# A change to a kernel

A Trainium2 kernel in Tile. Each change is traced through the code before it is run; then its result is given, and at the end why.

## The reference

~~~python
import math
import jax, jax.numpy as jnp
from jax import lax
import numpy as np
D_MODEL = 2048
BATCH = 1
SEQ = 256
DEPTH = 1
LRU_WIDTH = D_MODEL
LRU_HEADS = 16
LRU_HEAD_DIM = LRU_WIDTH // LRU_HEADS
CONV_W = 4
LRU_C = 8.0
HEAD_DIM = 128
N_Q_HEADS = 16
N_KV_HEADS = 4
GQA_GROUP = N_Q_HEADS // N_KV_HEADS
WINDOW = 128
ATTN_WIDTH = N_Q_HEADS * HEAD_DIM
KV_WIDTH = N_KV_HEADS * HEAD_DIM
N_BRANCHES = 2
C_IN = 2 * LRU_WIDTH + ATTN_WIDTH + 2 * KV_WIDTH + N_BRANCHES * D_MODEL
SPLITS = tuple(np.cumsum([LRU_WIDTH, LRU_WIDTH, ATTN_WIDTH, KV_WIDTH, KV_WIDTH]).tolist())
FFN_HIDDEN = int(math.ceil(8 * D_MODEL / 3 / 256) * 256)
N_MOD = 6
EPS = 1e-6
kernel_name = "hybrid_rglru_swa_sink_adaln_block"
def rms_norm(x, g):
    xf = x.astype(jnp.float32)
    inv = lax.rsqrt(jnp.mean(xf * xf, axis=-1, keepdims=True) + EPS)
    return (xf * inv).astype(x.dtype) * g
def modulate(h, shift, scale):
    return h * (1 + scale) + shift
def causal_depthwise_conv(u, w, b):
    S = u.shape[1]
    up = jnp.pad(u, ((0, 0), (CONV_W - 1, 0), (0, 0)))
    out = b
    for k in range(CONV_W):
        out = out + up[:, k:k + S, :] * w[k]
    return out
def rg_lru(u, wa, ba, wx, bx, lam):
    B, S, C = u.shape
    uh = u.reshape(B, S, LRU_HEADS, LRU_HEAD_DIM)
    r = jax.nn.sigmoid(jnp.einsum('bshi,hij->bshj', uh, wa).reshape(B, S, C) + ba)
    i = jax.nn.sigmoid(jnp.einsum('bshi,hij->bshj', uh, wx).reshape(B, S, C) + bx)
    log_a = -LRU_C * r.astype(jnp.float32) * jax.nn.softplus(-lam.astype(jnp.float32))
    a = jnp.exp(log_a)
    beta = jnp.sqrt(-jnp.expm1(2.0 * log_a))
    inp = beta * (i * u).astype(jnp.float32)
    def combine(left, right):
        a1, b1 = left
        a2, b2 = right
        return a1 * a2, a2 * b1 + b2
    _, h = lax.associative_scan(combine, (a, inp), axis=1)
    return h.astype(u.dtype)
def sliding_window_attention(q, k, v, sinks):
    B, S = q.shape[0], q.shape[1]
    nb = S // WINDOW
    qb = q.reshape(B, nb, WINDOW, N_KV_HEADS, GQA_GROUP, HEAD_DIM)
    kb = k.reshape(B, nb, WINDOW, N_KV_HEADS, HEAD_DIM)
    vb = v.reshape(B, nb, WINDOW, N_KV_HEADS, HEAD_DIM)
    pad = ((0, 0), (1, 0), (0, 0), (0, 0), (0, 0))
    kw = jnp.concatenate([jnp.pad(kb, pad)[:, :-1], kb], axis=2)
    vw = jnp.concatenate([jnp.pad(vb, pad)[:, :-1], vb], axis=2)
    s = jnp.einsum('bnqhgd,bnkhd->bnhgqk', qb, kw).astype(jnp.float32) * (HEAD_DIM ** -0.5)
    qi = jnp.arange(WINDOW)[:, None]
    kk = jnp.arange(2 * WINDOW)[None, :]
    band = (kk > qi) & (kk <= qi + WINDOW)
    blk = jnp.arange(nb)[:, None, None]
    valid = band[None] & (blk * WINDOW + kk[None] - WINDOW >= 0)
    s = jnp.where(valid[None, :, None, None], s, -jnp.inf)
    sink = sinks.astype(jnp.float32).reshape(N_KV_HEADS, GQA_GROUP)[None, None, :, :, None, None]
    m = jnp.maximum(jnp.max(s, axis=-1, keepdims=True), sink)
    p = jnp.exp(s - m)
    denom = jnp.sum(p, axis=-1, keepdims=True) + jnp.exp(sink - m)
    p = (p / denom).astype(v.dtype)
    o = jnp.einsum('bnhgqk,bnkhd->bnqhgd', p, vw)
    return o.reshape(B, S, ATTN_WIDTH)
def setup_inputs(seed: int = 0) -> dict:
    key = jax.random.key(seed)
    ks = jax.random.split(key, 24)
    f32 = jnp.float32
    def nrm(k, shape, scale):
        return jax.random.normal(k, shape, f32) * scale
    a0 = jax.random.uniform(ks[11], (DEPTH, LRU_WIDTH), f32, 0.9, 0.999)
    p0 = a0 ** (1.0 / LRU_C)
    lru_lambda = jnp.log(p0) - jnp.log1p(-p0)
    return {
        "x": nrm(ks[0], (BATCH, SEQ, D_MODEL), 1.0),
        "c": nrm(ks[1], (BATCH, D_MODEL), 1.0),
        "ada_w": nrm(ks[2], (DEPTH, D_MODEL, N_MOD * D_MODEL), D_MODEL ** -0.5),
        "ada_b": nrm(ks[3], (DEPTH, N_MOD * D_MODEL), 0.01),
        "norm1_g": 1.0 + nrm(ks[4], (DEPTH, D_MODEL), 0.02),
        "w_in": nrm(ks[5], (DEPTH, D_MODEL, C_IN), D_MODEL ** -0.5),
        "b_in": nrm(ks[6], (DEPTH, C_IN), 0.01),
        "conv_w": nrm(ks[7], (DEPTH, CONV_W, LRU_WIDTH), CONV_W ** -0.5),
        "conv_b": nrm(ks[8], (DEPTH, LRU_WIDTH), 0.01),
        "lru_wa": nrm(ks[9], (DEPTH, LRU_HEADS, LRU_HEAD_DIM, LRU_HEAD_DIM), LRU_HEAD_DIM ** -0.5),
        "lru_ba": nrm(ks[10], (DEPTH, LRU_WIDTH), 0.01),
        "lru_wx": nrm(ks[12], (DEPTH, LRU_HEADS, LRU_HEAD_DIM, LRU_HEAD_DIM), LRU_HEAD_DIM ** -0.5),
        "lru_bx": nrm(ks[13], (DEPTH, LRU_WIDTH), 0.01),
        "lru_lambda": lru_lambda,
        "sinks": nrm(ks[14], (DEPTH, N_Q_HEADS), 0.5),
        "w_lru_out": nrm(ks[15], (DEPTH, LRU_WIDTH, D_MODEL), LRU_WIDTH ** -0.5),
        "w_attn_out": nrm(ks[16], (DEPTH, ATTN_WIDTH, D_MODEL), ATTN_WIDTH ** -0.5),
        "w_o": nrm(ks[17], (DEPTH, D_MODEL, D_MODEL), D_MODEL ** -0.5),
        "norm2_g": 1.0 + nrm(ks[18], (DEPTH, D_MODEL), 0.02),
        "w_ffn_in": nrm(ks[19], (DEPTH, D_MODEL, 2 * FFN_HIDDEN), D_MODEL ** -0.5),
        "w_ffn_out": nrm(ks[20], (DEPTH, FFN_HIDDEN, D_MODEL), FFN_HIDDEN ** -0.5),
        "final_g": 1.0 + nrm(ks[21], (D_MODEL,), 0.02),
    }
def reference(x, c, ada_w, ada_b, norm1_g, w_in, b_in, conv_w, conv_b, lru_wa, lru_ba,
              lru_wx, lru_bx, lru_lambda, sinks, w_lru_out, w_attn_out, w_o, norm2_g,
              w_ffn_in, w_ffn_out, final_g):
    B, S, _ = x.shape
    c_act = jax.nn.silu(c)
    for l in range(DEPTH):
        mod = (c_act @ ada_w[l] + ada_b[l])[:, None, :]
        sh1, sc1, g1, sh2, sc2, g2 = jnp.split(mod, N_MOD, axis=-1)
        h = modulate(rms_norm(x, norm1_g[l]), sh1, sc1)
        proj = h @ w_in[l] + b_in[l]
        u, lru_gate, q, k, v, mix_gates = jnp.split(proj, SPLITS, axis=-1)
        u = causal_depthwise_conv(u, conv_w[l], conv_b[l])
        y_lru = rg_lru(u, lru_wa[l], lru_ba[l], lru_wx[l], lru_bx[l], lru_lambda[l])
        y_lru = y_lru * jax.nn.gelu(lru_gate, approximate=True)
        y_attn = sliding_window_attention(
            q.reshape(B, S, N_Q_HEADS, HEAD_DIM),
            k.reshape(B, S, N_KV_HEADS, HEAD_DIM),
            v.reshape(B, S, N_KV_HEADS, HEAD_DIM),
            sinks[l])
        gate_lru, gate_attn = jnp.split(jax.nn.sigmoid(mix_gates), N_BRANCHES, axis=-1)
        merged = gate_lru * (y_lru @ w_lru_out[l]) + gate_attn * (y_attn @ w_attn_out[l])
        x = x + g1 * (merged @ w_o[l])
        h2 = modulate(rms_norm(x, norm2_g[l]), sh2, sc2)
        gate, up = jnp.split(h2 @ w_ffn_in[l], 2, axis=-1)
        x = x + g2 * ((jax.nn.silu(gate) * up) @ w_ffn_out[l])
    return rms_norm(x, final_g)
_drawn_inputs = setup_inputs
def setup_inputs(seed=0):
    import zlib
    import numpy as np
    out = dict(_drawn_inputs(seed))
    spreads = {}
    factors = {'ada_b': 2.782,
     'norm1_g': 4.259,
     'b_in': 4.816,
     'conv_b': 5.821,
     'lru_ba': 40.35,
     'lru_bx': 27.97,
     'sinks': 7.97,
     'norm2_g': 4.583,
     'final_g': 7.701}
    for name, (base, spread) in spreads.items():
        noise = np.random.default_rng([zlib.crc32(name.encode()), seed]).standard_normal(out[name].shape)
        drawn = base * np.exp(spread * noise) if base else spread * noise
        out[name] = __import__('jax').numpy.asarray(drawn.astype(out[name].dtype))
    for name, factor in factors.items():
        out[name] = (out[name] * factor).astype(out[name].dtype)
    return out
~~~

## The kernel

This version passes the check below. Parts that the changes do not touch are left out, as marked.

~~~python
import math
from contextlib import ExitStack
import concourse.bass as bass
import concourse.tile as tile
from concourse import mybir
from concourse.masks import make_identity
from concourse._compat import with_exitstack
F32 = mybir.dt.float32
F32R = mybir.dt.float32r
AF = mybir.ActivationFunctionType
ALU = mybir.AluOpType
AX = mybir.AxisListType
PSUM = bass.MemoryType.PSUM
P = 128
D = 2048
S = 256
NK = D // P
HID = 5632
NH = HID // P
EPS = 1e-6
NEG = -1.0e30
QK = 128 ** -0.5
CH = 1024
V_C, V_N1, V_N2 = 0, 16, 32
V_BIN = 48
V_CW = V_BIN + 88
V_CB = V_CW + 64
V_BA, V_BX, V_LAM = V_CB + 16, V_CB + 32, V_CB + 48
V_ADA = V_CB + 64
V_SINK = V_ADA + 96
NV = V_SINK + 16
SL_U, SL_LG, SL_Q, SL_K, SL_V, SL_GL, SL_GA = 0, 4, 8, 12, 13, 14, 18
ADA_T = (0, 1, 2, 3, 4)
PIECES = ((0, 3), (3, 7), (7, 11), (11, 16))
AHEAD, N_HI, N_LO, N_ADA, N_B4 = 6, 4, 3, 2, 23
SLACK = 1.5
T_PE, T_DVE, T_ACT, T_DMA = 2.62 / 1024, 1.13 / 1024, 0.95 / 1024, 1.46 / 1024
@with_exitstack
def hybrid_layer(
    ctx: ExitStack, tc, vecs, x_t, c_row, ada_t, ada_g, w_in, bv_row, lru_w, w_lru, w_att, w_o,
    w_f1, w_f2a, w_f2b, w_f2c, fg_row, out,
):
    nc = tc.nc
    ctx.enter_context(tc.manual_schedule())
    const = ctx.enter_context(tc.tile_pool(name="const", bufs=1))
    wp = ctx.enter_context(tc.tile_pool(name="wp", bufs=1))
    hp = ctx.enter_context(tc.tile_pool(name="hp", bufs=2))
    bp = ctx.enter_context(tc.tile_pool(name="bp", bufs=N_B4))
    ap_ = ctx.enter_context(tc.tile_pool(name="ap", bufs=1))
    sp = ctx.enter_context(tc.tile_pool(name="sp", bufs=2))
    ps_w = ctx.enter_context(tc.tile_pool(name="ps_w", bufs=4, space=PSUM))
    ps_m = ctx.enter_context(tc.tile_pool(name="ps_m", bufs=4, space=PSUM))
    dp = ctx.enter_context(tc.tile_pool(name="dp", bufs=1, space=bass.MemoryType.DRAM))
    used = {"b4": 0, "m": 0}
    room = {"b4": N_B4 - 1, "m": 4}
    def free(b4=0, m=0):
        used["b4"] -= b4
        used["m"] -= m
    def b4(name, dt=F32, shape=(4, S)):
        used["b4"] += 1
        return bp.tile([P, *shape], dt, tag="b4", name=name)
    def wtile(name):
        return ps_w.tile([P, 2, S], F32, tag="w", name=name)
    def mtile(name):
        used["m"] += 1
        return ps_m.tile([P, 512], F32, tag="m", name=name)
    def f32(ap):
        return ap.bitcast(F32)
    def rows(t):
        return slice(t * P, (t + 1) * P)
    c_ = [b4(f"c{i}", F32, (CH,)) for i in range(2)]
    for i in range(2):
        nc.sync.dma_start(c_[i][0:1, :], c_row[:, i * CH:(i + 1) * CH])
    vec = const.tile([P, NV], F32, name="vec")
    nc.sync.dma_start(vec, vecs)
    def load_x(name):
        ts = []
        for q in range(4):
            t = b4(f"{name}{q}")
            nc.sync.dma_start(t, x_t[:, 4 * q:4 * q + 4, :])
            ts.append(t)
        return ts
    xT = load_x("xT")
    ones = const.tile([P, P], F32, name="ones")
    nc.vector.memset(ones, 1.0)
    cact = const.tile([P, NK], F32, name="cact")
    nc.scalar.activation(cact, vec[:, V_C:V_C + NK], AF.Silu)
    crow = ap_.tile([P, D], F32, tag="pal", name="crow")
    for i in range(4):
        ps = mtile(f"c_ps{i}")
        nc.tensor.matmul(
            ps, lhsT=ones[0:1, :], rhs=c_[i // 2][0:1, (i % 2) * 512:(i % 2 + 1) * 512], start=True, stop=True
        )
        nc.scalar.activation(crow[:, i * 512:(i + 1) * 512], ps, AF.Silu)
    free(b4=2, m=4)
    ident = const.tile([P, P], F32, name="ident")
    make_identity(nc, ident)
    mask = const.tile([P, 256], F32, name="mask")
    nc.vector.memset(mask, 0.0)
    nc.gpsimd.affine_select(
        out=mask[:, 0:P], in_=mask[:, 0:P], compare_op=ALU.is_gt, fill=NEG, base=0,
# ... lines 102 to 107 left out
    eps_t = const.tile([P, 1], F32, name="eps_t")
    nc.vector.memset(eps_t, EPS)
    clock = {"pe": 0.0, "dve": 0.0, "act": 0.0, "dma": 0.0}
    def charge(dve=0.0, act=0.0):
        clock["dve"] = max(clock["dve"], clock["pe"]) + dve
        clock["act"] = max(clock["act"], clock["pe"]) + act
    def load_time(cols):
        clock["dma"] = max(clock["dma"], clock["pe"]) + cols * T_DMA
        return clock["dma"] + 2
    posts = []
    sides = []
    def run_posts():
        for g in list(posts):
            try:
                charge(*next(g))
            except StopIteration:
                posts.remove(g)
    class Side:
        def __init__(self, gen, most=1):
            self.gen, self.most = gen, most
            self.cost = next(gen)
        def fits(self):
            c = self.cost
            return all(n == 0 or used[k] + n <= room[k] for k, n in zip(("b4", "m"), c[2:4])) and (len(c) < 5 or c[4]())
        def advance(self, force=False):
            if self.cost is None or not (force or self.fits()):
                return False
            charge(*self.cost[:2])
            self.cost = next(self.gen, None)
            return True
        def finish(self):
            while self.cost is not None:
                if not self.advance():
                    clock["pe"] += 1
    def run_sides(end):
        for s in sides:
            for _ in range(s.most):
                if s.cost is None:
                    break
                if max(clock["dve"], clock["pe"]) + s.cost[0] > end + SLACK:
                    if s.fits():
                        return
                    break
                if max(clock["act"], clock["pe"]) + s.cost[1] > end + SLACK or not s.advance():
                    break
    items = []
    live = {}
    at = {"load": 0, "hi": 0, "lo": 0}
    def do_load(i):
        src, cols = items[i][0], items[i][1]
        raw = wp.tile([P, CH], F32, tag="raw", name=f"raw{i}", bufs=AHEAD - 1)
        nc.sync.dma_start(raw[:, :cols], src)
        live[i] = [raw, None, None, load_time(cols)]
    def do_hi(i):
        cols, keep = items[i][1], items[i][4]
        if keep:
            hi = b4(f"hi{i}", F32R, (CH,))
        else:
            hi = wp.tile([P, CH], F32R, tag="hi", name=f"hi{i}", bufs=N_HI)
        nc.scalar.copy(hi[:, :cols], live[i][0][:, :cols])
        clock["act"] = max(clock["act"], live[i][3])
        charge(0, cols * T_ACT)
        live[i][1], live[i][3] = hi, clock["act"]
    def do_lo(i):
        cols, keep = items[i][1], items[i][4]
        if keep:
            lo = b4(f"lo{i}", F32R, (CH,))
        else:
            lo = wp.tile([P, CH], F32R, tag="lo", name=f"lo{i}", bufs=N_LO)
        raw, hi = live[i][0], live[i][1]
        nc.vector.tensor_tensor(lo[:, :cols], raw[:, :cols], f32(hi[:, :cols]), op=ALU.subtract)
        clock["dve"] = max(clock["dve"], live[i][3])
        charge(cols * T_DVE, 0)
        live[i][2], live[i][3] = lo, clock["dve"]
        live[i][0] = None
    def upto(what, fn, n):
        while at[what] < min(n, len(items)):
            fn(at[what])
            at[what] += 1
    def step(i):
        _, cols, mm, post, _, weight = items[i]
        run_posts()
        upto("load", do_load, i + AHEAD)
        upto("hi", do_hi, i + N_HI)
        upto("lo", do_lo, i + N_LO)
        _, hi, lo, t = live.pop(i)
        clock["pe"] = max(clock["pe"], t)
        end = clock["pe"] + cols * T_PE * weight
        mm(hi, lo)
        run_sides(end)
        clock["pe"] = end
        if post is not None:
            posts.append(post())
    def mm3(ps, l, r, start, stop):
        (lh, ll), (rh, rl) = l, r
        nc.tensor.matmul(ps, lhsT=lh, rhs=rh, start=start, stop=False, skip_group_check=True)
        nc.tensor.matmul(ps, lhsT=lh, rhs=rl, start=False, stop=False, skip_group_check=True)
        nc.tensor.matmul(ps, lhsT=ll, rhs=rh, start=False, stop=stop, skip_group_check=True)
    def add_slab(slab, name, act, k0, k1, post, in_rows=False, before=None):
        banks = []
        def products(a, b):
            def go(hi, lo):
                if a == k0:
                    if before is not None:
                        before()
                    banks.extend(wtile(f"{name}_{k0}_{i}") for i in range(2))
                for kt in range(a, b):
                    first, last = kt == k0, kt == k1 - 1
                    ah, al = act(kt)
                    c0 = (kt - a) * 512
                    if in_rows:
                        w = (hi[:, c0:c0 + 512], lo[:, c0:c0 + 512])
                        for t in range(2):
                            mm3(
                                banks[t].rearrange("p j n -> p (j n)"), (ah[:, rows(t)], al[:, rows(t)]), w, first, last
                            )
                    else:
                        for f in range(4):
                            cs = slice(c0 + f * P, c0 + (f + 1) * P)
                            mm3(
                                banks[f // 2][:, f % 2, :], (hi[:, cs], lo[:, cs]), (ah, al), first and f % 2 == 0, last
                            )
            return go
        for a in range(k0, k1, 2):
            b = min(a + 2, k1)
            items.append((
                slab[:, a * 512:b * 512], (b - a) * 512, products(a, b), (lambda: post(banks)) if b == k1 else None,
                False, 1,
            ))
    modc = const.tile([P, 6, NK], F32, name="modc")
    def ada_cols(todo, first=()):
        got = {}
        def fetch(i):
            if i < len(first):
                raws = first[i]
            elif i < len(todo):
                raw = wp.tile([P, D], F32, tag="araw", name=f"aw{todo[i][0]}_{todo[i][1]}", bufs=N_ADA)
                nc.sync.dma_start(raw, ada_t[ADA_T.index(todo[i][0]), todo[i][1]])
                raws = [raw]
            else:
                return
            got[i] = raws, load_time(D)
        yield 0, 0
        for i in range(N_ADA - 1):
            fetch(i)
        for i, (m, kt) in enumerate(todo):
            yield D * T_DVE + 0.1, 0, 0, 0, lambda: got[i][1] < clock["pe"] + 1.5
            fetch(i + N_ADA - 1)
            raws = got.pop(i)[0]
            v = V_ADA + m * NK + kt
            start, dst = vec[:, v:v + 1], modc[:, m, kt:kt + 1]
            n = D // len(raws)
            for j, r in enumerate(raws):
                nc.vector.tensor_tensor_reduce(
                    out=r, in0=r, in1=crow[:, j * n:(j + 1) * n], op0=ALU.mult, op1=ALU.add, scale=1.0,
                    scalar=start, accum_out=dst,
                )
                start = dst
            if m in (1, 4):
                g = (V_N1 if m == 1 else V_N2) + kt
                nc.vector.scalar_tensor_tensor(dst, dst, 1.0, vec[:, g:g + 1], op0=ALU.add, op1=ALU.mult)
            if m == 0:
                yield from modulated(kt)
    h_hi = hp.tile([P, NK, S], F32R, tag="h", name="h_hi")
    h_lo = hp.tile([P, NK, S], F32R, tag="h", name="h_lo")
    def hact(kt):
        while kt not in h_done:
            if not ada.advance():
                clock["pe"] += 1
        return h_hi[:, kt, :], h_lo[:, kt, :]
    normed = {}
    def x_norm(q, rx):
        nc.vector.tensor_tensor(xT[q], xT[q], rx.unsqueeze(1).broadcast_to([P, 4, S]), op=ALU.mult)
        normed[q] = True
    h_done = set()
    def modulated(kt):
        q = kt // 4
        if q not in normed:
            yield 1.13, 0
            x_norm(q, rx)
        yield 0, 0.9
        tj = sp.tile([P, S], F32, tag="t2", name=f"hx{kt}")
        nc.scalar.activation(
            tj, xT[q][:, kt % 4, :], AF.Identity, bias=modc[:, 0, kt:kt + 1], scale=modc[:, 1, kt:kt + 1],
        )
        nc.scalar.copy(h_hi[:, kt, :], tj)
        yield 0.33, 0
        nc.vector.tensor_tensor(h_lo[:, kt, :], tj, f32(h_hi[:, kt, :]), op=ALU.subtract)
        h_done.add(kt)
        if len(h_done) == NK:
            free(b4=4)
    START = [s + g for g in range(4) for s in (SL_U, SL_LG)] + [SL_K, SL_V] + list(range(SL_Q, SL_Q + 4))
    ready = set()
    acc = {}
    def start_post(i, s):
        def post(banks):
            if i == 0:
                acc[s] = b4(f"acc{s}")
            a = acc[s]
            if i > 0:
                for b in range(2):
                    a2 = a[:, 2 * b:2 * b + 2, :]
                    nc.vector.tensor_tensor(a2, banks[b], a2, op=ALU.add)
                yield 1.2, 0
            elif s == SL_V:
                for b in range(2):
                    nc.vector.tensor_tensor(
                        a[:, 2 * b:2 * b + 2, :], banks[b], bvb.rearrange("p (j n) -> p j n", n=S), op=ALU.add
                    )
                yield 1.2, 0
            else:
                for f in range(4):
                    v = V_BIN + 4 * s + f
                    nc.scalar.activation(a[:, f, :], banks[f // 2][:, f % 2, :], AF.Identity, bias=vec[:, v:v + 1])
                yield 0, 1.6
            if i == 0 and s == SL_V:
                free(b4=1)
            if i == len(PIECES) - 1:
                ready.add(s)
        return post
    def piece_ready(i):
        k0, k1 = PIECES[i]
        def before():
            if i == len(PIECES) - 1:
                sides[:0] = mix
        return before
    for i, (k0, k1) in enumerate(PIECES):
        for s in START:
            add_slab(
                w_in[s], f"wi{s}", hact, k0, k1, start_post(i, s), s == SL_V,
                piece_ready(i) if s == START[0] else None,
            )
    items[1], items[2] = items[2], items[1]
    bcs = {}
    def ada_rows():
        got = []
        def fetch(c):
            if c < NK:
                raw = wp.tile([P, D], F32, tag="araw", name=f"ag{c}", bufs=N_ADA)
                nc.sync.dma_start(raw, ada_g[c])
                got.append((raw, load_time(D)))
        yield 0, 0
        fetch(0)
        pa = ap_.tile([P, D], F32, tag="pal", name="pa")
        for kt in range(NK):
            yield D * T_DVE, 0, 0, 0, lambda: got[kt][1] < clock["pe"] + 1.5
            fetch(kt + 1)
            raw = got[kt][0]
            if kt == 0:
                nc.vector.tensor_scalar(pa, raw, cact[:, 0:1], None, op0=ALU.mult)
            else:
                nc.vector.scalar_tensor_tensor(pa, raw, cact[:, kt:kt + 1], pa, op0=ALU.mult, op1=ALU.add)
        for c in range(4):
            yield 0.6, 0
            b = V_ADA + 5 * NK + 4 * c
            dg = sp.tile([P, 4, P], F32, tag="t2", name=f"dg{c}")
            nc.vector.tensor_tensor(
                dg, ident.unsqueeze(1).broadcast_to([P, 4, P]), vec[:, b:b + 4].unsqueeze(2).broadcast_to([P, 4, P]),
                op=ALU.mult,
            )
            yield 0, 0, 0, 1
            pb = mtile(f"pb{c}")
            cs = slice(c * 512, (c + 1) * 512)
            nc.tensor.matmul(pb, lhsT=ones, rhs=pa[:, cs], start=True, stop=False)
            nc.tensor.matmul(pb, lhsT=ones, rhs=dg.rearrange("p j n -> p (j n)"), start=False, stop=True)
            yield 0, 0.55
            nc.scalar.copy(pa[:, cs], pb)
            free(m=1)
        bcs[5] = pa
    nsp = const.tile([P, NK], F32, name="nsp")
    psp = const.tile([P, NK], F32, name="psp")
    def decay(_):
        lam = vec[:, V_LAM:V_LAM + NK]
        e_ = sp.tile([P, NK], F32, tag="sm", name="e_")
        z_ = sp.tile([P, NK], F32, tag="sm2", name="z_")
        w_ = sp.tile([P, NK], F32, tag="sm3", name="w_")
# ... lines 384 to 386 left out
        yield 0, 1.5
        nc.scalar.activation(z_, z_, AF.Exp, scale=-1.0)
        yield 1, 0
        nc.vector.tensor_scalar(w_, z_, 2.0, None, op0=ALU.add)
        nc.vector.reciprocal(w_, w_)
        nc.vector.tensor_tensor(z_, z_, w_, op=ALU.mult)
        nc.vector.tensor_tensor(w_, z_, z_, op=ALU.mult)
        nc.vector.memset(nsp, 1.0 / 19.0)
        for n in (17, 15, 13, 11, 9, 7, 5, 3, 1):
            if n in (15, 9, 3):
                yield 1, 0
            nc.vector.tensor_tensor(nsp, nsp, w_, op=ALU.mult)
            nc.vector.tensor_scalar(nsp, nsp, 1.0 / n, None, op0=ALU.add)
        yield 1, 0
        nc.vector.tensor_tensor(nsp, nsp, z_, op=ALU.mult)
# ... lines 402 to 407 left out
    def lru(g):
# ... lines 409 to 427 left out
        def sigmoids():
            for ps, dst, i, vb in waiting:
                for j in range(2):
                    h = 4 * g + 2 * i + j
                    nc.scalar.activation(dst[:, 2 * i + j, :], ps[:, j, :], AF.Sigmoid, bias=vec[:, vb + h:vb + h + 1])
            waiting.clear()
            free(m=2)
        for i in range(2):
# ... lines 436 to 438 left out
            for w, dst, vb in ((0, r, V_BA), (1, ig, V_BX)):
                ps = mtile(f"lr{g}{w}{i}").rearrange("p (j n) -> p j n", n=S)
                for j in range(2):
# ... lines 442 to 444 left out
                    )
                waiting.append((ps, dst, i, vb))
        free(b4=1)
        yield 0, 1.4
# ... lines 449 to 470 left out
        free(b4=5)
# ... lines 472 to 476 left out
        free(b4=1)
        y_hi[g], y_lo[g] = yh, yl
    at_hi, at_lo = {}, {}
    def attention(g):
# ... lines 481 to 485 left out
        for blk in range(2):
# ... lines 487 to 509 left out
            mx = sp.tile([P, 4], F32, tag="mx", name=f"mx{g}{blk}")
            nm = sp.tile([P, 4], F32, tag="nm", name=f"nm{g}{blk}")
            den = sp.tile([P, 4], F32, tag="den", name=f"den{g}{blk}")
            es = sp.tile([P, 4], F32, tag="es", name=f"es{g}{blk}")
# ... lines 514 to 535 left out
            for kb in range(blk + 1):
                pT = sp.tile([P, 512], F32, tag="t2", name=f"pT{g}{blk}{kb}")
# ... lines 538 to 551 left out
        free(b4=2)
        at_hi[g], at_lo[g] = oh, ol
    def mixers(todo):
        for f, g in todo:
            yield from f(g)
    gl, ga, m_hi, m_lo = {}, {}, {}, {}
    def gate_post(s, i, to):
        def post(banks):
            dst = b4(f"gate{s}")
            for f in range(4):
                b = V_BIN + 4 * s + f
                nc.scalar.activation(dst[:, f, :], banks[f // 2][:, f % 2, :], AF.Sigmoid, bias=vec[:, b:b + 1])
            to[i] = dst
            yield 0, 1.8
        return post
    def lru_post(s):
        def post(banks):
            if s == 3:
                free(b4=8)
            for i in range(2):
                a2 = gl[s][:, 2 * i:2 * i + 2, :]
                nc.vector.tensor_tensor(a2, banks[i], a2, op=ALU.mult)
            yield 1.2, 0
        return post
# ... lines 576 to 592 left out
    def force(g):
        return any([m.advance() for m in mix])
    def of(his, los, until=None):
        def act(kt):
            g = kt // 4
            while until is not None and g not in los:
                assert until(g), (used, [x.cost for x in mix])
            while until is None and g not in los:
                run_posts()
            return his[kt // 4][:, kt % 4, :], los[kt // 4][:, kt % 4, :]
        return act
# ... lines 604 to 613 left out
    x1d = dp.tile([S, D], F32, name="x1d")
# ... lines 615 to 638 left out
    def x_first():
        ada.finish()
    for s in range(4):
        add_slab(w_o[s], f"wo{s}", mact, 0, NK, o_post(s), before=x_first if s == 3 else None)
    def rows_of(s, t):
        pt = mtile(f"ptx{s}{t}")
        for j in range(4):
            nc.tensor.transpose(pt[:, j * P:(j + 1) * P], x1T[s][:, j, rows(t)], ident)
        return pt
    def rows_out(s, t, pt):
        xr = b4(f"xr{s}{t}", F32, (512,))
        nc.scalar.copy(xr, pt)
        nc.sync.dma_start(x1d[rows(t), s * 512:(s + 1) * 512], xr)
        free(b4=1, m=1)
    h2 = {}
    def second_norm():
# ... lines 655 to 659 left out
        hh = h2["hi"] = hp.tile([P, NK, S], F32R, tag="h", name="h2_hi")
        hl = h2["lo"] = hp.tile([P, NK, S], F32R, tag="h", name="h2_lo")
        ps = mtile("r2_ps")[:, 0:S]
# ... lines 663 to 665 left out
        sq = b4("sq3")
# ... lines 667 to 675 left out
        nc.scalar.activation(r2, ps, AF.Sqrt, bias=eps_t, scale=1.0 / D)
        nc.vector.reciprocal(r2, r2)
        free(m=1)
# ... lines 679 to 682 left out
        def scaled(p):
            for kt in (2 * p, 2 * p + 1):
                xk = x1T[kt // 4][:, kt % 4, :]
                nc.vector.scalar_tensor_tensor(xk, xk, modc[:, 4, kt:kt + 1], r2, op0=ALU.mult, op1=ALU.mult)
        def high(p):
            for kt in (2 * p, 2 * p + 1):
                nc.scalar.activation(
                    hh[:, kt, :], x1T[kt // 4][:, kt % 4, :], AF.Identity, bias=modc[:, 3, kt:kt + 1]
                )
        def low(p):
            for kt in (2 * p, 2 * p + 1):
                nc.vector.scalar_tensor_tensor(
                    hl[:, kt, :], x1T[kt // 4][:, kt % 4, :], modc[:, 3, kt:kt + 1], f32(hh[:, kt, :]),
                    op0=ALU.add, op1=ALU.subtract,
                )
        def rest():
            pts = []
            for p in range(NK // 2):
                if p < 4:
                    rows_out(2 + p // 2, p % 2, rows_of(2 + p // 2, p % 2))
                for stage, ahead in ((low, 1), (scaled, 3), (high, 2)):
                    if p + ahead < NK // 2:
                        stage(p + ahead)
                yield 1.33, 1.4
# ... lines 707 to 716 left out
    def gate_f_post(s):
        def post(banks):
            sg = silu[s] = b4(f"sg{s}")
            for i in range(2):
                nc.scalar.activation(sg[:, 2 * i:2 * i + 2, :], banks[i], AF.Silu)
            yield 0, 1.1
        return post
# ... lines 724 to 743 left out
    def last_first():
        ada_ffn.finish()
        x2 = fin["x2"] = hp.tile([P, 2, D], F32, tag="h", name="x2")
        fin["fg"] = hp.tile([P, D], F32, tag="h", name="fgb")
        fin["ss"] = const.tile([P, 2, 4], F32, name="ss3")
        for n in range(3):
            for t in range(2):
                pool, tag = ((ps_w, "w"), (ps_m, "m"))[n // 2]
                fin[t, n] = pool.tile([P, 512], F32, tag=tag, name=f"pf{t}{n}")
    def fetch_last():
        yield 0, 0
        nc.sync.dma_start(fin["fg"], fg_row.partition_broadcast(P))
        for t in range(2):
            yield 0, 0
            nc.sync.dma_start(fin["x2"][:, t, :], x1d[rows(t), :])
    def out_products(jobs, t2=(0, 1), hold=None, after=None):
        def go(hi, lo):
            if hold is not None:
                hold.extend((hi, lo, j) for j in jobs)
# ... lines 763 to 780 left out
    def residual(t, n):
        x2, ds_ = fin["x2"][:, t, n * 512:(n + 1) * 512], slice(n * 512, (n + 1) * 512)
        y = sp.tile([P, 512], F32, tag="t2", name=f"y{t}{n}")
        nc.vector.tensor_tensor(y, fin[t, n], bcs[5][:, ds_], op=ALU.mult)
        nc.vector.tensor_tensor(x2, y, x2, op=ALU.add)
        yield
        nc.scalar.activation(y, x2, AF.Square, accum_out=fin["ss"][:, t, n:n + 1])
    def first_blocks():
        for n in range(3):
            for t in range(2):
                g = residual(t, n)
                next(g)
                yield 1.2, 0
                next(g, None)
                yield 0, 0.7
        for t in range(2):
            x2 = fin["x2"][:, t, :3 * 512]
            nc.vector.tensor_tensor(x2, x2, fin["fg"][:, :3 * 512], op=ALU.mult)
            yield 1.7, 0
    for kt in range(0, NH, 2):
        for i in range(2):
            items.append((w_f2a[kt + i], CH, out_products([(kt + i, 0, 0), (kt + i, 1, 512)]), None, False, 1))
        items.append((
            w_f2b[kt // 2], CH, out_products([(kt, 2, 0), (kt + 1, 2, 512)]),
            first_blocks if kt == NH - 2 else None, False, 1,
        ))
    N_HOLD = 4
    held = []
    def finish(t):
        for _ in residual(t, 3):
            pass
        st = sp.tile([P, 1], F32, tag="st", name=f"st3{t}")
        nc.vector.tensor_reduce(st, fin["ss"][:, t, :], axis=AX.X, op=ALU.add)
        r = sp.tile([P, 1], F32, tag="r3", name=f"r3{t}")
        nc.scalar.activation(r, st, AF.Sqrt, bias=eps_t, scale=1.0 / D)
        nc.vector.reciprocal(r, r)
        x2, fg, o = fin["x2"][:, t, :], fin["fg"], out[rows(t), :]
        nc.scalar.activation(x2[:, :1024], x2[:, :1024], AF.Copy, scale=r)
        nc.sync.dma_start(o[:, :1024], x2[:, :1024])
        nc.vector.scalar_tensor_tensor(x2[:, 1536:], x2[:, 1536:], r, fg[:, 1536:], op0=ALU.mult, op1=ALU.mult)
        nc.vector.tensor_scalar(x2[:, 1024:1536], x2[:, 1024:1536], r, None, op0=ALU.mult)
        nc.sync.dma_start(o[:, 1024:], x2[:, 1024:])
    def last_rows():
        for hi, lo, j in held:
            out_products([j], (1,))(hi, lo)
    for kt in range(0, NH, 2):
        late = kt >= NH - 2 * N_HOLD
        items.append((
            w_f2c[kt // 2], CH,
            out_products(
                [(kt, 3, 0), (kt + 1, 3, 512)], (0,) if late else (0, 1), held if late else None,
                last_rows if kt == NH - 2 else None,
            ),
            None, late, 0.5 if late else 1,
        ))
    todo = iter([(decay, 0)] + [(f, g) for f in (lru, attention) for g in range(4)])
    mix = [Side(mixers(todo)) for _ in range(2)]
    ada_ffn = Side(ada_rows())
    cols = [(m, kt) for kt in range(NK) for m in (1, 0)] + [(m, kt) for m in (2, 4, 3) for kt in range(NK)]
    first = []
    for i in range(4):
        parts = []
        for j in range(2):
            n = 2 * i + j
            r = wp.tile([P, CH], F32, tag="raw", name=f"af{n}", bufs=AHEAD - 1) if n < 5 else b4(f"af{n}", F32, (CH,))
            nc.sync.dma_start(r, ada_t[ADA_T.index(cols[i][0]), cols[i][1], :, j * CH:(j + 1) * CH])
            parts.append(r)
        first.append(parts)
    upto("load", do_load, AHEAD - 1)
    ada = Side(ada_cols(cols, first), 2)
    sides.append(ada)
    sqx = []
    for q in range(4):
        sq = b4(f"sqx{q}")
        nc.scalar.activation(sq, xT[q], AF.Square)
        sqx.append(sq)
    rx_ps = mtile("rx_ps")[:, 0:S]
    for kt in range(NK):
        nc.tensor.matmul(rx_ps, lhsT=ones, rhs=sqx[kt // 4][:, kt % 4, :], start=kt == 0, stop=kt == NK - 1)
    rx = const.tile([P, S], F32, name="rx")
    nc.scalar.activation(rx, rx_ps, AF.Sqrt, bias=eps_t, scale=1.0 / D)
    free(b4=7, m=1)
    ada.advance(True)
    ada.advance(True)
    nc.vector.reciprocal(rx, rx)
    x_norm(0, rx)
    while 0 not in h_done:
        ada.advance(True)
    upto("hi", do_hi, N_HI - 1)
    while 1 not in h_done:
        ada.advance(True)
    bvb = b4("bvb", F32, (512,))
    nc.sync.dma_start(bvb, bv_row.partition_broadcast(P))
    clock.update(pe=0.0, dve=0.0, act=0.0, dma=0.0)
    for i in range(len(items)):
        step(i)
    finish(0)
    finish(1)
def _layout(i):
    import numpy as np
    f = lambda n: np.asarray(i[n])
    col = lambda v: v.reshape(-1, P).T
    def slabs(w):
        n = w.shape[1] // 512
        return w.reshape(NK, P, n, 512).transpose(2, 1, 0, 3).reshape(n, P, NK * 512)
    def pairs(w):
        return w.reshape(NH // 2, 2, P, 512).transpose(0, 2, 1, 3).reshape(NH // 2, P, CH)
    ada_w, ada_b = f("ada_w")[0], f("ada_b")[0]
    vecs = np.concatenate(
        [col(f("c")[0]), col(f("norm1_g")[0]), col(f("norm2_g")[0]), col(f("b_in")[0])]
        + [col(f("conv_w")[0, k]) for k in range(4)]
        + [col(f("conv_b")[0]), col(f("lru_ba")[0]), col(f("lru_bx")[0]), col(f("lru_lambda")[0]), col(ada_b)]
        + [np.broadcast_to(f("sinks")[0], (P, 16))],
        axis=1,
    )
    a_t = np.stack([ada_w[:, m * D:(m + 1) * D].T.reshape(NK, P, D) for m in ADA_T])
    lru = np.stack([f("lru_wa")[0], f("lru_wx")[0]]).reshape(2, 4, 4, P, P).transpose(1, 3, 0, 2, 4)
    w2 = f("w_ffn_out")[0]
    made = {
        "vecs": vecs, "x_t": f("x")[0].T.reshape(NK, P, S).transpose(1, 0, 2), "c_row": f("c"), "ada_t": a_t, "ada_g": ada_w[:, 5 * D:].reshape(NK, P, D),
        "w_in": slabs(f("w_in")[0]), "bv_row": f("b_in")[0, 6656:7168], "lru_w": lru,
        "w_lru": slabs(f("w_lru_out")[0]), "w_att": slabs(f("w_attn_out")[0]), "w_o": slabs(f("w_o")[0]),
        "w_f1": slabs(f("w_ffn_in")[0]), "w_f2a": w2[:, :CH].reshape(NH, P, CH),
        "w_f2b": pairs(w2[:, CH:CH + 512]), "w_f2c": pairs(w2[:, CH + 512:]),
        "fg_row": f("final_g"),
    }
    return {k: np.ascontiguousarray(v) for k, v in made.items()}
def kernel(**inputs):
    import concourse.bacc as _bacc
    from concourse.bass_utils import run_bass_kernel_spmd as _run
    nc = _bacc.Bacc("TRN2", target_bir_lowering=False, num_devices=1)
    arrays, args = {}, []
    for name, a in _layout(inputs).items():
        arrays[f"in_{name}_dram"] = a
        args.append(
            nc.dram_tensor(f"in_{name}_dram", a.shape, mybir.dt.from_np(a.dtype), kind="ExternalInput").ap()
        )
    args.append(nc.dram_tensor("out_dram", (S, D), F32, kind="ExternalOutput").ap())
    with tile.TileContext(nc) as tc:
        hybrid_layer(tc, *args)
    r = _run(nc, [arrays], core_ids=[0])
    return r.results[0]["out_dram"].reshape(1, S, D)
~~~

## The check

Each version is built for the chip and then run in the instruction-level simulator with its race detector on. The run must end, and the outputs must be finite and agree with the reference within bounds. A version can fail by a data race, a semaphore race, a deadlock, NaN or inf, wrong values, a read of memory that it has not written, or a refusal by the build. The simulator fills memory that was never written with NaN and refuses most reads of bytes that still belong to an earlier tile. Tile gives a tile its slot at its first write; tiles of one tag take their slots in the order in which the code first writes them, while other ready work may be reordered; a deadlock over slots is found when the kernel is built. The race detector takes semaphore waits and drains, with what follows from them, as order. Queue order serves between TensorE's matmuls and transposes, except in the row-tile case below; on another engine it does not order a compute instruction's write after an earlier compute instruction's read, whatever the distance. It also counts as data races, when nothing orders them, two engines on one PSUM bank and 32-partition quadrant, reads included; two matmuls from different row tiles of one tiling mode into one bank and quadrant; and two Pool instructions in which different Q7 cores both read or both write the same 16 partitions, the cores being counted from each operand's start partition. A wait on an engine's compute instruction covers its earlier compute instructions. Most reads of SBUF or PSUM bytes last written under another tensor's name are refused, padding included.

## Change 1, to the kernel above

~~~diff
--- before.py
+++ after.py
@@ -32,12 +32,14 @@
 SL_U, SL_LG, SL_Q, SL_K, SL_V, SL_GL, SL_GA = 0, 4, 8, 12, 13, 14, 18
 ADA_T = (0, 1, 2, 3, 4)
 PIECES = ((0, 3), (3, 7), (7, 11), (11, 16))
-AHEAD, N_HI, N_LO, N_ADA, N_B4 = 6, 4, 3, 2, 23
-SLACK = 1.5
+AHEAD, N_HI, N_LO, N_ADA, N_B4 = 6, 4, 3, 4, 23
+SLACK, LATE = 2.0, 1.5
+N_SPARE = 3
+N_K = 2
 T_PE, T_DVE, T_ACT, T_DMA = 2.62 / 1024, 1.13 / 1024, 0.95 / 1024, 1.46 / 1024
 @with_exitstack
 def hybrid_layer(
-    ctx: ExitStack, tc, vecs, x_t, c_row, ada_t, ada_g, w_in, bv_row, lru_w, w_lru, w_att, w_o,
+    ctx: ExitStack, tc, vecs, x_t, c_row, ada_k, ada_t, ada_g, w_in, bv_row, lru_w, w_lru, w_att, w_o,
     w_f1, w_f2a, w_f2b, w_f2c, fg_row, out,
 ):
     nc = tc.nc
@@ -135,6 +137,9 @@
             charge(*self.cost[:2])
             self.cost = next(self.gen, None)
             return True
+        def finish_to(self, there):
+            while not there():
+                assert self.advance(True)
         def finish(self):
             while self.cost is not None:
                 if not self.advance():
@@ -235,67 +240,82 @@
                 False, 1,
             ))
     modc = const.tile([P, 6, NK], F32, name="modc")
-    def ada_cols(todo, first=()):
-        got = {}
-        def fetch(i):
-            if i < len(first):
-                raws = first[i]
-            elif i < len(todo):
-                raw = wp.tile([P, D], F32, tag="araw", name=f"aw{todo[i][0]}_{todo[i][1]}", bufs=N_ADA)
-                nc.sync.dma_start(raw, ada_t[ADA_T.index(todo[i][0]), todo[i][1]])
-                raws = [raw]
+    class Halves:
+        def __init__(self, srcs):
+            self.srcs, self.got, self.n, self.own = srcs, [], 0, 0
+            self.spare = lambda: False
+        def fetch(self):
+            while self.n < len(self.srcs):
+                if self.own < N_ADA:
+                    t = wp.tile([P, CH], F32, tag="araw", name=f"aw{self.n}", bufs=N_ADA)
+                    self.own += 1
+                    kind = "own"
+                elif self.spare():
+                    t = b4(f"aw{self.n}", F32, (CH,))
+                    kind = "b4"
+                else:
+                    return
+                nc.sync.dma_start(t, self.srcs[self.n])
+                self.n += 1
+                self.got.append((t, kind, load_time(CH)))
+        def here(self):
+            return bool(self.got) and self.got[0][2] < clock["pe"] + LATE
+        def take(self):
+            t, kind, _ = self.got.pop(0)
+            if kind == "own":
+                self.own -= 1
             else:
-                return
-            got[i] = raws, load_time(D)
+                free(b4=1)
+            return t
+    cols_done = set()
+    def ada_cols(todo, halves):
         yield 0, 0
-        for i in range(N_ADA - 1):
-            fetch(i)
-        for i, (m, kt) in enumerate(todo):
-            yield D * T_DVE + 0.1, 0, 0, 0, lambda: got[i][1] < clock["pe"] + 1.5
-            fetch(i + N_ADA - 1)
-            raws = got.pop(i)[0]
+        for m, kt in todo:
             v = V_ADA + m * NK + kt
             start, dst = vec[:, v:v + 1], modc[:, m, kt:kt + 1]
-            n = D // len(raws)
-            for j, r in enumerate(raws):
+            for j in range(2):
+                if not halves.got:
+                    halves.fetch()
+                yield CH * T_DVE + 0.1, 0, 0, 0, halves.here
+                r = halves.take()
                 nc.vector.tensor_tensor_reduce(
-                    out=r, in0=r, in1=crow[:, j * n:(j + 1) * n], op0=ALU.mult, op1=ALU.add, scale=1.0,
+                    out=r, in0=r, in1=crow[:, j * CH:(j + 1) * CH], op0=ALU.mult, op1=ALU.add, scale=1.0,
                     scalar=start, accum_out=dst,
                 )
                 start = dst
+                halves.fetch()
             if m in (1, 4):
                 g = (V_N1 if m == 1 else V_N2) + kt
                 nc.vector.scalar_tensor_tensor(dst, dst, 1.0, vec[:, g:g + 1], op0=ALU.add, op1=ALU.mult)
-            if m == 0:
-                yield from modulated(kt)
+            cols_done.add((m, kt))
     h_hi = hp.tile([P, NK, S], F32R, tag="h", name="h_hi")
     h_lo = hp.tile([P, NK, S], F32R, tag="h", name="h_lo")
     def hact(kt):
         while kt not in h_done:
-            if not ada.advance():
+            if not hmod.advance() and not ada.advance():
                 clock["pe"] += 1
         return h_hi[:, kt, :], h_lo[:, kt, :]
-    normed = {}
-    def x_norm(q, rx):
+    normed = set()
+    h_done = set()
+    def x_norm(q):
         nc.vector.tensor_tensor(xT[q], xT[q], rx.unsqueeze(1).broadcast_to([P, 4, S]), op=ALU.mult)
-        normed[q] = True
-    h_done = set()
-    def modulated(kt):
-        q = kt // 4
-        if q not in normed:
-            yield 1.13, 0
-            x_norm(q, rx)
-        yield 0, 0.9
-        tj = sp.tile([P, S], F32, tag="t2", name=f"hx{kt}")
-        nc.scalar.activation(
-            tj, xT[q][:, kt % 4, :], AF.Identity, bias=modc[:, 0, kt:kt + 1], scale=modc[:, 1, kt:kt + 1],
-        )
-        nc.scalar.copy(h_hi[:, kt, :], tj)
-        yield 0.33, 0
-        nc.vector.tensor_tensor(h_lo[:, kt, :], tj, f32(h_hi[:, kt, :]), op=ALU.subtract)
-        h_done.add(kt)
-        if len(h_done) == NK:
-            free(b4=4)
+        normed.add(q)
+    def modulated():
+        for kt in range(NK):
+            q = kt // 4
+            if q not in normed:
+                yield 1.13, 0
+                x_norm(q)
+            yield 0, 0.9, 0, 0, lambda: {(0, kt), (1, kt)} <= cols_done
+            tj = sp.tile([P, S], F32, tag="t2", name=f"hx{kt}")
+            nc.scalar.activation(
+                tj, xT[q][:, kt % 4, :], AF.Identity, bias=modc[:, 0, kt:kt + 1], scale=modc[:, 1, kt:kt + 1],
+            )
+            nc.scalar.copy(h_hi[:, kt, :], tj)
+            yield 0.33, 0
+            nc.vector.tensor_tensor(h_lo[:, kt, :], tj, f32(h_hi[:, kt, :]), op=ALU.subtract)
+            h_done.add(kt)
+        free(b4=4)
     START = [s + g for g in range(4) for s in (SL_U, SL_LG)] + [SL_K, SL_V] + list(range(SL_Q, SL_Q + 4))
     ready = set()
     acc = {}
@@ -330,6 +350,7 @@
         def before():
             if i == len(PIECES) - 1:
                 sides[:0] = mix
+                halves.spare = lambda: False
         return before
     for i, (k0, k1) in enumerate(PIECES):
         for s in START:
@@ -340,23 +361,19 @@
     items[1], items[2] = items[2], items[1]
     bcs = {}
     def ada_rows():
-        got = []
-        def fetch(c):
-            if c < NK:
-                raw = wp.tile([P, D], F32, tag="araw", name=f"ag{c}", bufs=N_ADA)
-                nc.sync.dma_start(raw, ada_g[c])
-                got.append((raw, load_time(D)))
+        got = Halves([ada_g[kt, :, j * CH:(j + 1) * CH] for kt in range(NK) for j in range(2)])
         yield 0, 0
-        fetch(0)
+        got.fetch()
         pa = ap_.tile([P, D], F32, tag="pal", name="pa")
         for kt in range(NK):
-            yield D * T_DVE, 0, 0, 0, lambda: got[kt][1] < clock["pe"] + 1.5
-            fetch(kt + 1)
-            raw = got[kt][0]
-            if kt == 0:
-                nc.vector.tensor_scalar(pa, raw, cact[:, 0:1], None, op0=ALU.mult)
-            else:
-                nc.vector.scalar_tensor_tensor(pa, raw, cact[:, kt:kt + 1], pa, op0=ALU.mult, op1=ALU.add)
+            for j in range(2):
+                yield CH * T_DVE, 0, 0, 0, got.here
+                raw, p = got.take(), pa[:, j * CH:(j + 1) * CH]
+                if kt == 0:
+                    nc.vector.tensor_scalar(p, raw, cact[:, 0:1], None, op0=ALU.mult)
+                else:
+                    nc.vector.scalar_tensor_tensor(p, raw, cact[:, kt:kt + 1], p, op0=ALU.mult, op1=ALU.add)
+                got.fetch()
         for c in range(4):
             yield 0.6, 0
             b = V_ADA + 5 * NK + 4 * c
@@ -836,39 +853,76 @@
     todo = iter([(decay, 0)] + [(f, g) for f in (lru, attention) for g in range(4)])
     mix = [Side(mixers(todo)) for _ in range(2)]
     ada_ffn = Side(ada_rows())
-    cols = [(m, kt) for kt in range(NK) for m in (1, 0)] + [(m, kt) for m in (2, 4, 3) for kt in range(NK)]
+    cols = [(m, kt) for kt in range(NK) for m in (1, 0) if m == 0 or kt >= N_K] + [(m, kt) for m in (2, 4, 3) for kt in range(NK)]
+    halves = Halves([
+        ada_t[ADA_T.index(m), kt, :, j * CH:(j + 1) * CH] for m, kt in cols for j in range(2)
+    ])
+    ada = Side(ada_cols(cols, halves), 3)
+    hmod = Side(modulated(), 2)
+    sides.extend((hmod, ada))
     first = []
-    for i in range(4):
+    for kt in range(N_K):
         parts = []
         for j in range(2):
-            n = 2 * i + j
-            r = wp.tile([P, CH], F32, tag="raw", name=f"af{n}", bufs=AHEAD - 1) if n < 5 else b4(f"af{n}", F32, (CH,))
-            nc.sync.dma_start(r, ada_t[ADA_T.index(cols[i][0]), cols[i][1], :, j * CH:(j + 1) * CH])
+            r = b4(f"ak{kt}{j}", F32, (CH,))
+            nc.sync.dma_start(r, ada_k[kt, :, j * CH:(j + 1) * CH])
             parts.append(r)
         first.append(parts)
+        halves.spare = lambda: halves.n < 2 * kt + 2
+        halves.fetch()
+        upto("load", do_load, kt + 1)
+    halves.spare = lambda: halves.n < 2 * N_K + 4
+    halves.fetch()
     upto("load", do_load, AHEAD - 1)
-    ada = Side(ada_cols(cols, first), 2)
-    sides.append(ada)
     sqx = []
     for q in range(4):
         sq = b4(f"sqx{q}")
         nc.scalar.activation(sq, xT[q], AF.Square)
         sqx.append(sq)
+        if q in (1, 2):
+            nc.vector.tensor_tensor(sqx[0], sqx[0], sq, op=ALU.add)
     rx_ps = mtile("rx_ps")[:, 0:S]
-    for kt in range(NK):
-        nc.tensor.matmul(rx_ps, lhsT=ones, rhs=sqx[kt // 4][:, kt % 4, :], start=kt == 0, stop=kt == NK - 1)
+    for q in (0, 3):
+        for k in range(4):
+            nc.tensor.matmul(rx_ps, lhsT=ones, rhs=sqx[q][:, k, :], start=q + k == 0, stop=q + k == 6)
     rx = const.tile([P, S], F32, name="rx")
     nc.scalar.activation(rx, rx_ps, AF.Sqrt, bias=eps_t, scale=1.0 / D)
-    free(b4=7, m=1)
+    free(b4=4, m=1)
+    scales = []
+    for kt, halves_k in enumerate(first):
+        ps = mtile(f"sc{kt}")
+        for k in range(NK):
+            h, c0 = halves_k[k // 8], (k % 8) * P
+            nc.tensor.matmul(
+                ps[:, 0:1], lhsT=h[:, c0:c0 + P], rhs=cact[:, k:k + 1], start=k == 0, stop=k == NK - 1
+            )
+        scales.append(ps)
+    def scale_col(kt):
+        v = V_ADA + NK + kt
+        dst = modc[:, 1, kt:kt + 1]
+        nc.vector.tensor_tensor(dst, scales[kt][:, 0:1], vec[:, v:v + 1], op=ALU.add)
+        nc.vector.scalar_tensor_tensor(dst, dst, 1.0, vec[:, V_N1 + kt:V_N1 + kt + 1], op0=ALU.add, op1=ALU.mult)
+        cols_done.add((1, kt))
+        free(b4=2, m=1)
+    halves.spare = lambda: len(halves.got) - halves.own < N_SPARE
     ada.advance(True)
     ada.advance(True)
     nc.vector.reciprocal(rx, rx)
-    x_norm(0, rx)
-    while 0 not in h_done:
+    x_norm(0)
+    ada.advance(True)
+    scale_col(0)
+    hmod.finish_to(lambda: 0 in h_done)
+    upto("hi", do_hi, 1)
+    upto("lo", do_lo, 1)
+    while (0, 1) not in cols_done:
         ada.advance(True)
-    upto("hi", do_hi, N_HI - 1)
-    while 1 not in h_done:
+    scale_col(1)
+    hmod.finish_to(lambda: 1 in h_done)
+    upto("hi", do_hi, 2)
+    upto("lo", do_lo, 2)
+    while (0, 2) not in cols_done:
         ada.advance(True)
+    hmod.finish_to(lambda: 2 in h_done)
     bvb = b4("bvb", F32, (512,))
     nc.sync.dma_start(bvb, bv_row.partition_broadcast(P))
     clock.update(pe=0.0, dve=0.0, act=0.0, dma=0.0)
@@ -896,8 +950,10 @@
     a_t = np.stack([ada_w[:, m * D:(m + 1) * D].T.reshape(NK, P, D) for m in ADA_T])
     lru = np.stack([f("lru_wa")[0], f("lru_wx")[0]]).reshape(2, 4, 4, P, P).transpose(1, 3, 0, 2, 4)
     w2 = f("w_ffn_out")[0]
+    a_k = ada_w[:, D:D + N_K * P].reshape(NK, P, N_K, P).transpose(2, 1, 0, 3).reshape(N_K, P, D)
     made = {
-        "vecs": vecs, "x_t": f("x")[0].T.reshape(NK, P, S).transpose(1, 0, 2), "c_row": f("c"), "ada_t": a_t, "ada_g": ada_w[:, 5 * D:].reshape(NK, P, D),
+        "vecs": vecs, "x_t": f("x")[0].T.reshape(NK, P, S).transpose(1, 0, 2), "c_row": f("c"), "ada_k": a_k,
+        "ada_t": a_t, "ada_g": ada_w[:, 5 * D:].reshape(NK, P, D),
         "w_in": slabs(f("w_in")[0]), "bv_row": f("b_in")[0, 6656:7168], "lru_w": lru,
         "w_lru": slabs(f("w_lru_out")[0]), "w_att": slabs(f("w_attn_out")[0]), "w_o": slabs(f("w_o")[0]),
         "w_f1": slabs(f("w_ffn_in")[0]), "w_f2a": w2[:, :CH].reshape(NH, P, CH),
~~~

### Trace

1. The hunks in order.
   - Constants: `N_ADA` 2→4, `SLACK` 2.0, new `LATE`, `N_SPARE`, `N_K`; new DRAM input `ada_k`.
   - `Side.finish_to`: forced advances until a condition holds.
   - `Halves`: half-rows [128,1024], in tag `araw` (4 slots) or tag `b4`; `ada_cols` consumes them.
   - `modulated` becomes one generator over all `kt`, with its own `Side` named `hmod`; `normed` is a set; `hact` drives both sides.
   - `before` turns `halves.spare` off at the last piece.
   - `ada_rows` moves to halves.
   - Setup: new `cols`, `ak` tiles in `b4`, sums of `sqx`, `sc` tiles in tag `m`, `scale_col`, a new opening sequence.
   - `_layout` builds `a_k`.

2. Space in SBUF. `araw` was 2 × 8 KiB and is now 4 × 4 KiB, so it is equal. `N_B4` stays 23, and no other tile grows.

3. Does `b4` overflow in setup? Live: `xT` 4 (after `free(b4=2, m=4)`), `ak` 4, then spares. First `fetch` takes 4 own halves, so `n` is 4; `spare` with `halves.n < 2` stops it, and `< 4` stops it at `kt` 1. Then `halves.n < 2 * N_K + 4` gives 4 spares, up to n = 8. `sqx` adds 4. The sum is 16, or 18 with the old `c_` tiles, which is under 23. `free(b4=4)` leaves 12.

4. Does it overflow later? `N_SPARE` caps spares at 3 once the first four are used up. `xT` 4, 14 `acc` and 3 spares make 21. From the last piece `spare` is false, and the spares drain through `take`. Mixers are held by `room` through `fits`. The bodies of `lru` and `attention` are partly left out, so their exact demand is not formed here; nothing printed shows a cycle.

5. Slots of `araw`. `take` lowers `own` to 3, the multiply is issued, then `halves.fetch()` opens the fifth tile. Its DMA waits for the release of the first, whose last reader is already issued. The later `ada_rows` instance starts with its own count of zero, after its generator is first advanced; any of its tiles waits for readers issued by `ada`, whose order `x_first` with `ada.finish()` closes before the final parts. No self-wait appears.

6. Scale columns by matmul. `a_k` is `[kt, p, k, col]`, so `h[:, c0:c0 + P]` with `k // 8` and `(k % 8) * P` is the block of input rows k and 128 output columns. With `rhs=cact[:, k:k + 1]` the product is the column of scale `kt`. k=0 starts, k=15 stops, output [128,1] in one bank. `rx_ps`, `sc0`, `sc1` use three of four `m` banks. `scale_col` has one PSUM input and one SBUF input, which the Trainium skill's PSUM page allows (at most one tensor input from PSUM on VectorE). The bias column `V_ADA + NK + kt` is m=1, correct. The lower formula matches the one in `ada_cols`.

7. Sum of squares. `sqx[0]` gains q=1 and q=2; matmuls run for q 0 and 3. `q + k == 0` is the first only; `q + k == 6` is q=3, k=3 only. All 16 tiles are counted once.

8. Order of columns. `cols` begins (0,0), (0,1), (1,2), (0,2). Two forced advances: the first leaves `yield 0, 0` and stops at the half yield; the second multiplies half 0. The third, after `x_norm(0)`, multiplies half 1 and adds (0,0). `scale_col(0)` adds (1,0). So both columns exist before `hmod` reads `modc[:, 0:2, 0]`. For kt 1 and 2 the loops `while (0, 1)` and `while (0, 2)` do the same, and (1,2) precedes (0,2).

9. What does `hmod` do on its first advance? `Side.__init__` runs `self.cost = next(gen)`, so `hmod = Side(modulated(), 2)` starts the generator at once. There kt=0, q=0, and `normed` is the empty set, as `x_norm(0)` comes far below. So `if q not in normed:` is taken and the generator is suspended at `yield 1.13, 0`, inside that branch.

10. Later setup issues `nc.vector.reciprocal(rx, rx)` and `x_norm(0)`, which runs `nc.vector.tensor_tensor(xT[q], xT[q], rx..., op=ALU.mult)` and adds 0 to `normed`. Then `hmod.finish_to(lambda: 0 in h_done)` calls `advance(True)`, and `next` resumes after that yield, where the next line is `x_norm(q)` with q=0. The test is not evaluated again. `xT[0]` is multiplied by `rx` a second time.

11. Could anything remove the second product? `normed.add(q)` is no guard inside `x_norm`, and no line rewrites `xT[0]` between. In the old code `modulated(0)` was entered through `yield from` after `x_norm(0, rx)`, so the test saw q in `normed`. For q = 1, 2, 3 the test and the product both run within `hmod` alone, so those are scaled once.

12. The size. Features 0 to 511 of `h` carry x·rx² in place of x·rx. x is standard normal over 2048 features, so a row's rms departs from 1 by about 1/sqrt(4096), near 1.6 %. A quarter of `h` is off by that much, row by row, so projections move by roughly 0.8 %. `norm1_g` is scaled by 4.259, which makes q and k several units wide and the scores tens wide; a shift of under one per cent there moves softmax weights by tens of per cent in contested rows. The kernel splits every weight into `hi` and `lo` parts to hold near-fp32 accuracy, which points to tight bounds. The error is finite.

13. Remaining places. `free(b4=4)` runs once, when the generator ends after kt=15. `hact` advances `hmod` or `ada`, or lets the modelled clock run until `here` is true. `upto("lo", do_lo, 1)` follows `do_hi` of the same item, and `live[0]` holds both. `ada_rows` accumulates each half of `pa` separately, with `kt == 0` initialising both halves.

14. Weighing. The double normalisation of `xT[0]` is fixed by Python order, so it occurs on every schedule, with properly ordered VectorE accesses and no NaN. The other doubt, `b4` pressure in partly omitted mixers, is only possible. The forecast is that the run ends with finite values that miss the reference; the remaining chance is that the bounds are loose enough for a shift of about one per cent.

Verdict before the run: it gives wrong values (chance of passing: 7 in 100).

### Result

The version gave wrong values.

~~~text
output 0 (1, 256, 2048): relative error 3.007e-02 (under 2e-2 is asked for); farthest at (0, 78, 254): -7.770914077758789 for -4.036756992340088
~~~

## Trying a fix

Step 10 found it: `xT[0]` is scaled by `rx` twice, which accounts for relative error 3.007e-02 against the bound 2e-2. `modulated` needs the neutral first yield that `ada_cols` and `ada_rows` have, so the test on `normed` follows `x_norm(0)`.

~~~diff
--- before.py
+++ after.py
@@ -302,4 +302,5 @@
         normed.add(q)
     def modulated():
+        yield 0, 0
         for kt in range(NK):
             q = kt // 4
~~~

Constructing `hmod` now stops at `yield 0, 0`; the first forced advance comes after `x_norm(0)`, finds 0 in `normed` and goes to the activation's yield. Quarters 1 to 3 keep their single product. No tile or count in `used` changes, and one VectorE multiply disappears. A smaller numerical fault hidden under the first remains possible but none is visible, so a pass is likely. Chance of passing: 94 in 100.

The patched version passed the check.

The run confirms step 10's cause: one added `yield 0, 0` brings the output within the bound, though the patched version was not run on a chip. It cures the fault: the second product is gone from the emitted program. It adds no wait and keeps every part of the change. Deleting setup's explicit `x_norm(0)` would also serve, since `hmod` would then do the product.

## Why change 1 failed

`Side.__init__` calls `next(gen)` at once, so a generator's code before its first yield runs at construction. A test of shared state placed there answers for that moment. Originally `modulated(kt)` was entered by `yield from` only after `x_norm(0, rx)`, so its test came late enough. A chip would compute the same double product, since both multiplies were in the emitted program.

The trace in hindsight. The forecast was right, and steps 9 and 10 decided it. Step 12's arithmetic recounts: 1/sqrt(4096) is 1.56 %, and half of that is 0.78 %. Its "points to tight bounds" is false: the bound is 2e-2, which 0.8 % alone would have met, so further growth, likely in the softmax and only estimated there, mattered. Its "splits every weight" is too wide: the halves from `ada_t` and `ada_g` and the tiles from `ada_k` are used whole in fp32. Step 5 closed the `araw` sharing between `ada` and `ada_ffn` by `x_first`, but the printed lines do not show where `ada_ffn` joins `sides`, so that rested on left-out lines. Step 4's doubt over `b4` is settled: the failing version and the patched version both built and ran to the end.

To carry over. When a generator moves into a wrapper that calls `next` in its constructor, find the yield where it suspends. If that yield, or any later one, stands between an "already done" test and an in-place update, check that no other code performs the update before the generator resumes.
